# A change to a kernel

A Trainium2 kernel in Tile. Each change is traced through the code before it is run; then its result is given, and at the end why.

## The inputs

From the reference program:

~~~python
D_MODEL = 1024
BATCH = 1
SEQ = 512
DEPTH = 2
HEAD_DIM = 64
ATTN_HEADS = 8
ATTN_KV_HEADS = 2
ATTN_GROUP = ATTN_HEADS // ATTN_KV_HEADS
WINDOW = 128
ATTN_BLOCK = 128
ROPE_THETA = 10000.0
RET_HEADS = 4
RET_DK = 64
RET_DV = 64
RET_CHUNK = 128
GLA_HEADS = 4
GLA_DK = 32
GLA_DV = 64
GLA_CHUNK = 64
GLA_GATE_RANK = 16
GLA_GATE_NORMALIZER = 16.0
EPS = 1e-6
ATTN_W = ATTN_HEADS * HEAD_DIM
RET_W = RET_HEADS * RET_DV
GLA_W = GLA_HEADS * GLA_DV
D_MIX = ATTN_W + RET_W + GLA_W
IN_SIZES = (
    ATTN_HEADS * HEAD_DIM, ATTN_KV_HEADS * HEAD_DIM, ATTN_KV_HEADS * HEAD_DIM, ATTN_W,
    RET_HEADS * RET_DK, RET_HEADS * RET_DK, RET_HEADS * RET_DV, RET_W,
    GLA_HEADS * GLA_DK, GLA_HEADS * GLA_DK, GLA_HEADS * GLA_DV, GLA_W,
    GLA_GATE_RANK,
)
D_IN = sum(IN_SIZES)
IN_SPLITS = [int(s) for s in np.cumsum(IN_SIZES)[:-1]]
GRID_W = 64
CTX_LEN = 256
Q_BLOCK = 128
NEG_INF = -1e30
A_Q_HEADS = 8
A_KV_HEADS = 2
A_GROUP = A_Q_HEADS // A_KV_HEADS
B_HEADS = 8
def setup_inputs(seed=0):
    out = dict(first_inputs(seed))
    for name, value in second_inputs(seed + 1).items():
        if name != "x":
            out[name + "_2"] = value
    return out
def setup_inputs(seed=0):
    import zlib
    import numpy as np
    out = dict(_drawn_inputs(seed))
    spreads = {}
    factors = {'b_mod': 2.86,
     'pre_norm_gain': 3.553,
     'post_norm_gain': 6.371,
     'attn_sinks': 8.0,
     'gla_gate_b': 8.0,
     'gla_norm_gain': 8.0,
     'ev_sink_2': 8.0,
     'ev_q_norm_2': 6.237,
     'od_qk_norm_2': 8.0,
     'od_lambda_2': 8.0,
     'od_subln_2': 2.746}
    for name, (base, spread) in spreads.items():
        noise = np.random.default_rng([zlib.crc32(name.encode()), seed]).standard_normal(out[name].shape)
        drawn = base * np.exp(spread * noise) if base else spread * noise
        out[name] = __import__('jax').numpy.asarray(drawn.astype(out[name].dtype))
    for name, factor in factors.items():
        out[name] = (out[name] * factor).astype(out[name].dtype)
    return out
~~~

## The kernel

This version passes the check below. Parts that the changes do not touch are left out, as marked.

~~~python
import math
from contextlib import ExitStack
from functools import partial
import numpy as np
import concourse.bass as bass
import concourse.tile as tile
from concourse import mybir
from concourse._compat import with_exitstack
F32 = mybir.dt.float32
F32R = mybir.dt.float32r
I32 = mybir.dt.int32
U8 = mybir.dt.uint8
# ... lines 13 to 19 left out
S = 512
NT = S // 128
CL = 256
NCT = CL // 128
TK = S + CL
# ... lines 25 to 28 left out
O1 = dict(zip("aq ak av ag rq rk rv rg gq gk gv gg ga".split(),
# ... lines 30 to 35 left out
def heads(off, hs, rows, width=64):
    return np.concatenate([off + h * width + rows for h in hs])
def _block1_cols():
# ... lines 39 to 49 left out
    tm = [np.r_[o["gv"] + r(256), o["ga"] + r(16)], np.r_[o["rv"] + r(256), o["av"] + r(128)]]
# ... lines 51 to 67 left out
def _units(w, idx):
    k = w.shape[0] // 128
# ... lines 70 to 72 left out
def _modw(w):
    k, c = w.shape
# ... lines 75 to 77 left out
def _xt(x):
    return x.reshape(x.shape[-2], KD, 128).transpose(2, 1, 0)
# ... lines 80 to 88 left out
def _consts():
# ... lines 90 to 114 left out
    blk = np.zeros((128, 2), np.float32)
    blk[:64, 0] = 1
    blk[64:, 1] = 1
# ... lines 118 to 120 left out
    c["blk"] = np.c_[blk, blk4, np.ones((128, 1))].astype(np.float32)
# ... lines 122 to 129 left out
    ph = np.repeat([math.pi / 2, 0.0], 64).astype(np.float32)
    c["freq"] = np.c_[f, ph].astype(np.float32)
# ... lines 132 to 147 left out
class Net:
# ... lines 149 to 153 left out
        self.ps = p("psum", space=PSUM)
# ... lines 155 to 163 left out
    def tl(self, pool, shape, dt, tag, bufs):
        return pool.tile(shape, dt, tag=tag, bufs=bufs, name=self.name(tag))
    def pg(self, shape, dt=F32):
        return self.tl(self.sb, shape, dt, "pg", 10)
    def rp(self, shape, dt=F32):
        return self.tl(self.sb, shape, dt, "rp", 9)
    def sm(self, shape, dt=F32):
        return self.tl(self.sb, shape, dt, "sm", 24)
    def area(self, pool, name, **bufs):
        return lambda kind, shape, dt=F32: self.tl(pool, shape, dt, name + kind, bufs[kind])
    def bank(self, shape, tag="b"):
        return self.tl(self.ps, shape, F32, tag, 2)
# ... lines 176 to 181 left out
    def new_h(self, T, pool=None):
        if T == S:
            return tuple(self.tl(self.sb, [128, KD, T], F32R, t, 1) for t in ("hh", "hl"))
        t = self.tl(self.sb if pool is None else pool, [128, 2, KD, T], F32R, "hh" if pool is None else "hc", 1)
        return t[:, 0], t[:, 1]
    def const(self, name, shape, dt=F32, src=None):
        t = self.cp.tile(shape, dt, tag=name, name=name)
        self.nc.sync.dma_start(t, self.I[name] if src is None else src)
        return t
    def const_r(self, t, shape, name):
        r = self.cp.tile(shape, F32R, tag=name, name=name)
        self.nc.vector.tensor_copy(r, t)
        return r
    def scr(self, shape, name):
        return self.dr.tile(shape, F32, tag=name, name=name)
    def weave(self, *streams, until=False):
        live = [[g, n, 0] for g, n in streams]
        first, result = live[0], None
        while live:
            s = min(live, key=lambda s: s[2] / s[1])
            try:
                next(s[0])
                s[2] += 1
            except StopIteration as e:
                live.remove(s)
                if s is first:
                    result = e.value
                    if until:
                        break
            self.tick()
        return result
# ... lines 213 to 218 left out
    def tick(self):
        if self.bg is None:
            return
        self.due += self.rate
        while self.due >= 1 and self.bg is not None:
            self.due -= 1
            if next(self.bg, self) is self:
                self.bg = None
    def drain(self):
        if self.bg is not None:
# ... lines 229 to 233 left out
    def mm(self, out, lhsT, rhs, start, stop):
        self.nc.tensor.matmul(out, lhsT, rhs, start=start, stop=stop)
    def mms(self, out, pairs):
        for i, (a, b) in enumerate(pairs):
            self.mm(out, a, b, i == 0, i == len(pairs) - 1)
    def lo(self, out, src, hi, scale=1.0, eng="pool"):
        if scale == 1.0 and eng == "pool":
            self.nc.gpsimd.tensor_sub(out, src, hi)
        else:
            self.nc.vector.scalar_tensor_tensor(out, src, scale, hi, op0=ALU.mult, op1=ALU.subtract)
    def split(self, src, hi, lo, scale=1.0, eng="pool"):
        if scale == 1.0:
            self.nc.scalar.copy(hi, src)
# ... lines 247 to 251 left out
    def weights(self, src, n):
# ... lines 253 to 257 left out
        nc.scalar.copy(hi[:, :n], raw[:, :n])
# ... lines 259 to 262 left out
    def dense(self, src, h, T, ks=range(KD), tag="d"):
        hi, lo = self.weights(src, len(ks) * 128)
        ps = self.bank([128, T], tag)
        pairs = []
        for i, k in enumerate(ks):
            w = slice(i * 128, i * 128 + 128)
            pairs += [(hi[:, w], h[0][:, k, :]), (hi[:, w], h[1][:, k, :])]
        for i, k in enumerate(ks):
# ... lines 271 to 273 left out
    def dense_tok(self, src, h, T, n, per):
# ... lines 275 to 277 left out
        for k0 in range(0, KD, per):
            m = min(per, KD - k0)
            hi, lo = self.weights(src[:, k0:k0 + m, :].rearrange("p k c -> p (k c)"), m * n)
            for t in range(nt):
                tok = slice(t * 128, t * 128 + 128)
                for i in range(m):
                    w = slice(i * n, i * n + n)
                    k = k0 + i
                    self.mm(views[t], h[0][:, k, tok], hi[:, w], k == 0, False)
                    self.mm(views[t], h[1][:, k, tok], hi[:, w], False, False)
                    self.mm(views[t], h[0][:, k, tok], lo[:, w], False, k == KD - 1)
        return views
    def three(self, ps, w, hs):
        pairs = []
        for (wh, wl), (hh, hl) in zip(w, hs):
# ... lines 293 to 310 stand in the diff
        nc.gpsimd.tensor_tensor(r, ms, self.mhalf[:, None, :].to_broadcast([128, nt, n]), op=ALU.pow)
        return r
    def spread(self, cols, T, reps=None):
        nt = T // 128
        ps = self.bank([128, T])
        if reps is None:
            src = lambda t: cols[:, t, :].to_broadcast([128, 128])
        else:
            n = 128 // reps
            rep = self.rp([128, nt, n, reps])
            self.nc.vector.tensor_copy(rep, cols[:, :, :, None].to_broadcast([128, nt, n, reps]))
            src = lambda t: rep[:, t].rearrange("p a b -> p (a b)")
        for t in range(nt):
            self.nc.tensor.transpose(ps[:, t * 128:t * 128 + 128], src(t), self.ident)
        return ps
    def square(self, x, T):
        sq = self.rp([128, T])
        self.nc.scalar.activation(sq, x, AF.Square)
        return sq
    def square_sums(self, xs, T):
        out = []
        for i, x in enumerate(xs):
# ... lines 333 to 338 left out
    def rstd(self, sq, T, width=D):
        r = self.spread(self.rstd_cols(sq, T, None, width), T)
        o = self.rp([128, T])
        self.nc.scalar.copy(o, r)
# ... lines 343 to 351 left out
    def prenorm_steps(self, x, T, gain, shift, pool=None):
        nc = self.nc
        n = x.shape[1]
        r = self.rstd(self.square_sums([x[:, k, :] for k in range(n)], T), T)
        h = self.new_h(T, pool)
        for k in range(n):
            t = self.rp([128, T])
            nc.vector.scalar_tensor_tensor(t, x[:, k, :], gain[:, k:k + 1], r, op0=ALU.mult, op1=ALU.mult)
            if k % 2:
                nc.scalar.activation(h[0][:, k, :], t, AF.Identity, bias=shift[:, k:k + 1])
                nc.vector.scalar_tensor_tensor(h[1][:, k, :], t, shift[:, k:k + 1], h[0][:, k, :],
                                               op0=ALU.add, op1=ALU.subtract)
# ... lines 364 to 378 left out
    def boundary(self, y, ysq, xsrc, gain, nxt, xdst):
        nc = self.nc
        with self.phase("x") as ph:
            x = ph.tile([128, KD, S], F32, name=self.name("x"))
# ... lines 383 to 385 left out
            if y is not None:
                yield from self.postnorm_steps(x, y, ysq, S, gain)
            if xdst is not None:
# ... lines 389 to 391 left out
            if nxt is not None:
                return (yield from self.prenorm_steps(x, S, *nxt))
    def proj(self, f, ps, y, sq, T, first=True, last=True):
        nc = self.nc
        dst = y[f // 4][:, f % 4, :]
        if first:
            nc.scalar.copy(dst, ps)
        else:
            nc.vector.tensor_add(dst, ps, dst)
        if not last:
            return None
        if sq is None:
            return self.square(dst, T)
        t = self.square(dst, T)
        nc.gpsimd.tensor_add(sq, sq, t)
        return sq
    def silu_vec(self, src, name):
        nc = self.nc
        v = self.const(name, [128, KD], src=src)
        t = self.sm([128, KD])
        nc.scalar.activation(t, v, AF.Tanh, scale=0.5)
        nc.vector.scalar_tensor_tensor(t, t, 1.0, v, op0=ALU.add, op1=ALU.mult)
        nc.vector.tensor_scalar(v, t, 0.5, None, op0=ALU.mult)
        return v
    def mods_new(self, bias, groups, vecs, name):
        cp = self.common
        outs = [cp.tile([128, n * KD], F32, tag=f"{name}{i}", name=f"{name}{i}") for i, (_, n) in enumerate(vecs)]
        b = cp.tile([128, groups * KD], F32, tag=name + "b", name=name + "b")
        self.nc.sync.dma_start(b, bias)
        return outs, b, vecs
    def mods(self, m, wsrc, groups):
        nc = self.nc
        outs, b, vecs = m
        for g in groups:
            use = [i for i, (_, n) in enumerate(vecs) if g < n]
            for half in range(2):
                acc = {i: self.tl(self.sb, [128, 512], F32, "wm", 2) for i in use}
                for k in range(KD):
# ... lines 430 to 432 left out
                    for i in use:
# ... lines 434 to 436 left out
                        else:
                            nc.vector.scalar_tensor_tensor(acc[i], raw, v, acc[i], op0=ALU.mult, op1=ALU.add)
                for i in use:
                    ps = self.bank([128, 4])
                    for f in range(4):
                        self.mm(ps[:, f:f + 1], acc[i][:, f * 128:f * 128 + 128], self.ones_col, True, True)
                    w = slice(g * KD + half * 4, g * KD + half * 4 + 4)
                    nc.vector.tensor_add(outs[i][:, w], ps, b[:, w])
    def gain1(self, gain, scale, name):
        t = self.common.tile([128, KD], F32, tag=name, name=name)
        self.nc.vector.scalar_tensor_tensor(t, scale, 1.0, gain, op0=ALU.add, op1=ALU.mult)
# ... lines 448 to 452 left out
    def rope(self, f1, f2, tab, T, scale=1.0):
        nc = self.nc
        out = []
        if tab is None:
# ... lines 457 to 477 left out
    def rope_both(self, x, tab, T):
        nc = self.nc
        hi, m = self.rp([128, T], F32R), self.rp([128, T])
        if tab is None:
# ... lines 482 to 492 left out
    def put(self, dst, src):
        self.nc.sync.dma_start(dst, src if src.dtype == F32 else src.bitcast(F32))
    def get(self, dst, src):
        self.nc.sync.dma_start(dst.bitcast(F32), src)
    def q_put(self, scr, pieces, h0, n=4, r=32):
        for xi, parts in enumerate(pieces):
            for hl, t in enumerate(parts):
                o = hl * 2 * r + xi * r
                self.put(scr[o:o + r, h0:h0 + n, :].rearrange("r h t -> h r t"), t)
    def k_put(self, scr, pieces, h0, c0, T, n=4):
        for xi, parts in enumerate(pieces):
            for hl, t in enumerate(parts):
                dst = scr[hl, xi * 32:xi * 32 + 32, h0:h0 + n, c0:c0 + T]
                self.put(dst.rearrange("r h t -> h r t"), t)
    def k_put_both(self, scr, parts, c0, T):
        for hl, t in enumerate(parts):
            for xi in range(2):
                dst = scr[hl, xi * 32:xi * 32 + 32, 0:2, c0:c0 + T]
                self.put(dst.rearrange("r h t -> h r t"), t[xi * 64:xi * 64 + 64])
    def k_get(self, at, scr, h, c0, T):
        out = []
        for hl in range(2):
            t = at("k", [128, T], F32R)
            for d in range(2):
                self.get(t[d * 64:d * 64 + 64], scr[hl, :, h, c0:c0 + T])
            out.append(t)
        return out
    def q_get(self, at, scr, h, T):
        t = at("q", [128, T], F32R)
        self.get(t, scr[:, h, :])
        return t
    def vsplit(self, ps, heads):
        t = self.tl(self.vp, [128, heads, 2, 64], F32R, f"v{heads}", 4)
# ... lines 526 to 532 stand in the diff
        nm = self.sm([128, n])
        sums = self.sm([128, n, 2])
        if packed:
            nc.vector.reduce_max(nm, sp, axis=AX.X, negate=True)
            if sink is not None:
                nc.vector.scalar_tensor_tensor(nm, sink, -1.0, nm, op0=ALU.mult, op1=ALU.min)
        P = []
        for m in range(n):
            s = sp[:, m, :] if packed else sp[m]()
            c = nm[:, m:m + 1]
            if not packed:
                nc.vector.reduce_max(c, s, axis=AX.X, negate=True)
                if sink is not None:
                    nc.vector.scalar_tensor_tensor(c, sink[:, m:m + 1], -1.0, c, op0=ALU.mult, op1=ALU.min)
            p = at("p", [128, s.shape[-1]])
            nc.scalar.activation(p, s, AF.Exp, bias=c, accum_out=sums[:, m, 0:1])
            P.append(p)
        r = self.sm([128, n])
        if sink is not None:
            nc.vector.tensor_add(nm, nm, sink)
            nc.scalar.activation(sums[:, :, 1], nm, AF.Exp)
            nc.vector.tensor_add(r, sums[:, :, 0], sums[:, :, 1])
# ... lines 555 to 564 stand in the diff
        o = self.bank([128, n], "d")
        for kt, key in kts:
            pt = self.bank([128, n])
            for m in range(len(P)):
                nc.tensor.transpose(pt[:, m * 128:m * 128 + 128], P[m][:, kt * 128:kt * 128 + 128], self.ident)
            hl = self.pg([128, n], F32R), self.pg([128, n], F32R)
            self.split_ps(pt, *hl)
            vs = vpairs(key)
# ... lines 573 to 590 stand in the diff
        nc.scalar.activation(t, ps, AF.Tanh, scale=0.5)
        nc.vector.scalar_tensor_tensor(t, t, 1.0, ps, op0=ALU.add, op1=ALU.mult)
        return t
    def headnorm(self, o, gain=None):
        nc = self.nc
        cols = self.rstd_cols([self.square(x, S) for x in o], S, self.blk[:, 0:2], 64)
        for i, x in enumerate(o):
            r = self.spread(cols[:, :, 2 * i:2 * i + 2], S, 64)
            if gain is None:
# ... lines 600 to 602 left out
    def split_o(self, o, T, pool=None):
# ... lines 604 to 607 left out
    def out_proj(self, wsrc, h, T, out=None):
        y, sq = self.oy(T), None
# ... lines 610 to 614 left out
    def result(self, g):
        return self.weave((g, 1))
    def angles(self):
        nc, I = self.nc, self.I
        new = lambda dt=F32: self.pg([128, S], dt)
        pi_ = new(I32)
        nc.sync.dma_start(pi_, I["positions"].to_broadcast([128, S]))
# ... lines 622 to 627 left out
        for unit, bits, parts in ((two_pi * 4096, 7, 5), (two_pi, 8, 4)):
# ... lines 629 to 632 left out
            for i in range(parts):
# ... lines 634 to 636 left out
                nc.vector.scalar_tensor_tensor(a, k, -c, a, op0=ALU.mult, op1=ALU.add)
        nc.vector.tensor_scalar(a, a, fr[:, 1:2], None, op0=ALU.add)
# ... lines 639 to 647 left out
    def load_angles(self, tab):
        out = []
        for i, t in enumerate(tab):
# ... lines 651 to 662 left out
    def gla(self, q, k, gv, ga, l, o, ph):
        nc = self.nc
        gw, gb = self.gw[l], self.gb[l]
        lg = self.bank([128, NT, 128])
        for t in range(NT):
            self.mm(lg[:, t, :], ga[:, t * 128:t * 128 + 128], gw, True, False)
            self.mm(lg[:, t, :], self.ones_row, gb, False, True)
        e = self.pg([128, NT, 128])
# ... lines 671 to 673 left out
        nc.vector.scalar_tensor_tensor(e, lg, 0.0, e, op0=ALU.min, op1=ALU.subtract)
        la = [self.tl(ph, [128, NT, 128], F32R, f"la{i}", 1) for i in range(2)]
        self.split(e, *la, 1.0 / 16.0)
        acc = self.tl(self.sb, [128, 4, S], F32, "oy", 2)
        A = [acc[:, t, :].rearrange("p (h i) -> p h i", h=4) for t in range(NT)]
        for t in range(NT):
            nc.gpsimd.memset(A[t], 0.0)
        HT = 2
        qblk = [[self.tl(ph, [128, HT, 4, 128], F32R, f"qb{i}{j}", 1) for i in range(2)] for j in range(2)]
# ... lines 683 to 686 left out
        tot = self.sm([128, 2])
        fx = self.tl(ph, [128, 2, 128], F32, "fx", 1)
        def factors(p):
            f = self.tl(ph, [128, NT, 3, 128], F32, "f", 2)
# ... lines 691 to 705 left out
        def level(zk, zq):
            kh, kl = self.pg([128, N2], F32R), self.pg([128, N2], F32R)
            self.split(zk, kh, kl)
            qb = qblk[count[0] % 2]
            count[0] += 1
            for h in range(4):
# ... lines 712 to 714 left out
                else:
                    nc.scalar.copy(qb[0][r, :, h, :], v4(zq[r]))
                self.lo(qb[1][r, :, h, :], v4(zq[r]), qb[0][r, :, h, :], eng="dve" if h % 2 else "pool")
            return kh, kl, qb
        def pair(lv, jk, jq):
            kh, kl, qb = lv
# ... lines 721 to 723 left out
            self.mms(fl(ps), [(kh[:, c], fl(qb[0][:, jq])), (kh[:, c], fl(qb[1][:, jq])), (kl[:, c], fl(qb[0][:, jq]))])
            return ps
        def prod(parts):
            z = self.pg([128, N2])
# ... lines 728 to 733 left out
        for lvl in (7, 0, 1, 2, 3, 4, 5, 6):
            if lvl < 7 and lvl % 3 == 0:
                f = factors(lvl // 3)
            m = self.gla_mask[:, lvl, None, :].to_broadcast([128, 4, 128])
            for t0 in range(0, NT, HT):
# ... lines 739 to 755 left out
        for jt in range(NT):
            for i0 in range(jt - jt % 2, NT, 2):
                its = range(max(i0, jt), i0 + 2)
                n = len(its) * 128
                hl = [self.tl(ph, [128, 4, n], F32R, "A", 2) for _ in range(2)]
                for x, it in enumerate(its):
# ... lines 762 to 768 left out
                for h in range(4):
                    v = gv[jt][:, h].rearrange("p a d -> p (a d)")
                    for i in range(2):
                        self.mm(acc[h // 2][:, h % 2, q0:q0 + n], v, hl[i][:, h, :],
                                jt == 0 and i0 == 0 and i == 0, jt == NT - 1 and i == 1)
                yield
        for h in range(4):
            self.halves(acc[h // 2][:, h % 2, :], [(o[h // 2][64 * (h % 2):64 * (h % 2) + 64], lambda a: a)], S)
    def retention(self, at, qscr, kscr, rv, o):
        nc = self.nc
        for h in range(4):
            q, k = self.q_get(at, qscr, h, S), self.k_get(at, kscr, h, 0, S)
# ... lines 781 to 783 left out
            for jt in range(NT):
# ... lines 785 to 788 left out
                p = self.pg([128, n])
                nc.vector.tensor_tensor(p, ps, dec[:, :n], op=ALU.mult)
                hi, lo = self.pg([128, n], F32R), self.pg([128, n], F32R)
                self.split(p, hi, lo)
                w = rv[jt][:, h].rearrange("p a d -> p (a d)")
                self.mm(acc[:, jt * 128:], w, hi, jt == 0, False)
                self.mm(acc[:, jt * 128:], w, lo, False, jt == NT - 1)
            self.halves(acc, [(o[h // 2][64 * (h % 2):64 * (h % 2) + 64], lambda a: a)], S)
            yield
    def window1(self, at, qscr, kscr, av, sink, o):
        for g in range(2):
            kh, kl = self.k_get(at, kscr, g, 0, S)
            q = [self.q_get(at, qscr, 4 * g + m, S) for m in range(4)]
            for b in range(NT):
                sp = self.wide().rearrange("p a (c n) -> p (a c) n", c=2)
                k0 = max(b - 1, 0) * 128
                kc = slice(k0, k0 + 256)
                for m in range(4):
                    qq = q[m][:, b * 128:b * 128 + 128]
# ... lines 808 to 817 stand in the diff
        fm = lambda i, tag="d": self.dense(I["w_in"][l, i].rearrange("p k c -> p (k c)"), h, S, tag=tag)
        ob = self.tl(self.sb, [128, 4, S], F32, "oy", 2)
        og, orr = [ob[:, 2], ob[:, 3]], [ob[:, 0], ob[:, 1]]
        rq, rk = self.scr([128, 4, S], f"rq{l}"), self.scr([2, 64, 4, S], f"rk{l}")
        aq, ak = self.scr([128, 8, S], f"aq{l}"), self.scr([2, 64, 2, S], f"ak{l}")
        gates = self.scr([128, KD, S], f"gate{l}")
        rv, av = [], []
        def project():
            tab = self.load_angles(self.rtab)
            self.q_put(rq, self.rope(partial(fm, 2), partial(fm, 3), tab, S), 0)
            yield
            self.k_put(rk, self.rope(partial(fm, 4), partial(fm, 5), tab, S), 0, 0, S)
# ... lines 830 to 833 left out
            for g in range(2):
                self.q_put(aq, self.rope(partial(fm, 7 + 2 * g), partial(fm, 8 + 2 * g), tab, S, 0.125), 4 * g)
# ... lines 836 to 843 left out
        with self.phase("gla") as ph:
            q, k = (self.tl(ph, [128, S], F32, "q", 2) for _ in range(2))
            nc.scalar.activation(q, fm(0), AF.Copy, scale=32 ** -0.5)
            nc.scalar.copy(k, fm(1))
            gv, ga = [], []
            for v in self.dense_tok(I["w_tok_a"][l], h, S, 272, 3):
                gv.append(self.vsplit(v[:, 0:256], 4))
                t = self.sm([128, 16])
                nc.scalar.copy(t, v[:, 256:272])
                ga.append(t)
            gt = self.bank([16, S])
            for t in range(NT):
                nc.tensor.transpose(gt[:, t * 128:t * 128 + 128], ga[t], self.ident)
            gaT = self.pg([16, S])
            nc.scalar.copy(gaT, gt)
            self.weave((self.gla(q, k, gv, gaT, l, og, ph), 22), (project(), 14))
        self.headnorm(og, self.gla_gain[:, l:l + 1])
        oa = self.tl(self.sb, [128, 4, S], F32, "oy", 2)
        with self.phase("mix") as ph:
            ra = self.area(ph, "r", k=4, q=4)
            wa = self.area(ph, "w", k=3, q=7, p=12)
            self.weave((self.retention(ra, rq, rk, rv, orr), 4),
# ... lines 866 to 868 left out
        with self.phase("gate") as ph:
            for k in (6, 7, 4, 5, 0, 1, 2, 3):
                g = self.tl(ph, [128, S], F32, "g", 4)
# ... lines 872 to 876 left out
    def setup(self):
# ... lines 878 to 880 left out
        self.blk = self.const("blk", [128, 7])
        self.ones_col = self.blk[:, 6:7]
# ... lines 883 to 892 left out
    def setup1(self):
# ... lines 894 to 896 left out
        for p in range(2):
            t = self.pg([128, 4, 128])
# ... lines 899 to 901 left out
        for p in range(3):
            t = self.pg([128, 3, 128])
            nc.sync.dma_start(t, I["gla_w"][:, 3 * p:3 * p + 3])
            nc.vector.tensor_copy(self.gla_w[:, 3 * p:3 * p + 3], t)
        t = self.pg([128, 2, 256])
        nc.sync.dma_start(t, I["amask"])
        self.amask = self.const_r(t, [128, 2, 256], "amask_r")
        self.sink1 = self.const("sink1", [128, 16], src=I["attn_sinks"].to_broadcast([128, 16]))
# ... lines 910 to 920 left out
    def setup2(self):
        nc, I = self.nc, self.I
        self.cp = self.common
        t = self.pg([128, 384])
        nc.sync.dma_start(t, I["bmask"])
        self.bmask = self.const_r(t, [128, 384], "bmask_r")
        self.sink2 = self.const("sink2", [128, 8], src=I["ev_sink"].to_broadcast([128, 8]))
# ... lines 928 to 932 left out
        lp = self.pg([128, 4, 64])
        nc.sync.dma_start(lp, I["od_lambda"].to_broadcast([128, 256]))
        pr = self.pg([128, 2, 64])
        nc.vector.tensor_tensor(pr, lp[:, 0::2, :], lp[:, 1::2, :], op=ALU.mult)
        sm = self.sm([128, 2])
        nc.vector.reduce_sum(sm, pr, axis=AX.X)
        nc.scalar.activation(sm, sm, AF.Exp)
        self.lam = self.cp.tile([128, 1], F32, name="lam")
        nc.vector.tensor_sub(self.lam, sm[:, 0:1], sm[:, 1:2])
        nc.vector.tensor_scalar(self.lam, self.lam, LAM_INIT, None, op0=ALU.add)
        self.eka = self.scr([2, 64, 2, TK], "eka")
        self.ekn = self.scr([2, 64, 8, TK], "ekn")
        self.ekp = self.scr([2, 32, TK], "ekp")
        self.evb = self.scr([128, TK // 128, 8, 128], "evb")
        self.okc = self.scr([2, 64, 2, TK], "okc")
        self.okd = self.scr([2, 64, 8, TK], "okd")
        self.ovc = self.scr([128, TK // 128, 2, 128], "ovc")
        self.ovd = self.scr([128, TK // 128, 2, 4, 128], "ovd")
    def vtrans(self, ps, T):
        nc = self.nc
        v = self.rp([128, T])
        nc.scalar.copy(v, ps)
# ... lines 955 to 964 left out
    def latent(self, fs, T, gains):
        nc = self.nc
        xs = []
        for f in fs:
            x = self.rp([128, T])
            nc.scalar.copy(x, f())
# ... lines 971 to 973 left out
        for i, (x, g) in enumerate(zip(xs, gains)):
# ... lines 975 to 979 left out
    def even_project(self, h, T, c0, rope):
# ... lines 981 to 984 left out
        sc = dict(q=self.scr([128, 8, T], "eq" + tag), qn=self.scr([128, 8, T], "eqn" + tag),
                  qp=self.scr([64, 8, T], "eqp" + tag))
        va = []
        def window():
# ... lines 989 to 991 left out
            for g in range(2):
                self.q_put(sc["q"], self.rope(partial(fm, 1 + 2 * g), partial(fm, 2 + 2 * g), tab, T, 0.125), 4 * g)
# ... lines 994 to 996 left out
        def latent():
            (ck,) = self.latent([partial(fm, 6)], T, [self.mla_gain[:, 2:3]])
            hi, lo = self.weights(I["ev_w_ukv"], 1024)
            for i in range(4):
# ... lines 1001 to 1004 left out
                for hl, p in enumerate(parts):
# ... lines 1006 to 1029 left out
            for hl, p in enumerate((hi, lo)):
                self.put(self.ekp[hl, :, c0:c0 + T], p)
            yield
            cq = self.latent([partial(fm, 7), partial(fm, 8)], T, [self.mla_gain[:, 0:1], self.mla_gain[:, 1:2]])
# ... lines 1034 to 1040 left out
            for i in range(4):
                parts = self.rp([128, T], F32R), self.rp([128, T])
                self.split_ps(up(*w, i), *parts, sb)
                for hl, p in enumerate(parts):
                    self.put(sc["qn"][hl * 64:hl * 64 + 64, 2 * i:2 * i + 2, :].rearrange("r h t -> h r t"), p)
            yield
            w = self.weights(src[:, 1024:], 512)
            self.q_put(sc["qp"], self.rope(partial(up, *w, 0), partial(up, *w, 1), tab, T, sb), 0, 8, 16)
            yield
        return sc, va, window, latent
    def even_window(self, at, qs, va, vac, o):
        for g in range(2):
            kh, kl = self.k_get(at, self.eka, g, 0, TK)
            q = [self.q_get(at, qs, 4 * g + m, S) for m in range(4)]
            for b in range(NT):
                t0, t1 = max(b - 1, 0), min(b + 1, NT - 1)
                n = (t1 - t0 + 1) * 128
                loc = slice(CL + t0 * 128, CL + t0 * 128 + n)
                mask = self.bmask[:, 128 if b == 0 else 0:][:, :n]
                def score(m):
                    w = self.wide()
                    qq = q[m][:, b * 128:b * 128 + 128]
                    self.mms(w[:, 0, 512 - n:], [(qq, kh[:, loc]), (qq, kl[:, loc]), (self.ident_r, mask)])
# ... lines 1064 to 1073 stand in the diff
            kh, kl = self.k_get(at, self.eka, g, 0, CL)
            q = [self.q_get(at, qs, 4 * g + m, CL) for m in range(4)]
            for b in range(NCT):
                sp = self.wide().rearrange("p a (c n) -> p (a c) n", c=2)
                for m in range(4):
# ... lines 1079 to 1088 stand in the diff
        for c in range(0, K, 512):
            e = min(c + 512, K)
            self.mms(w[:, c // 512, :e - c], [(q, k[:, c:e]) for q, k in pairs])
        return w.rearrange("p a c -> p (a c)")[:, :K]
    def even_latent(self, at, sc, T, K, o):
        nt = T // 128
        kp = at("kp", [128, K], F32R)
        for i in range(4):
            self.get(kp[32 * i:32 * i + 32], self.ekp[i // 2, :, :K])
        for hd in range(8):
            kh, kl = self.k_get(at, self.ekn, hd, 0, K)
            qn = self.q_get(at, sc["qn"], hd, T)
            qp = at("q", [128, T], F32R)
            for d in range(2):
                self.get(qp[d * 64:d * 64 + 64], sc["qp"][:, hd, :])
            v = at("v", [128, K // 128, 128], F32R)
            self.get(v, self.evb[:, :K // 128, hd, :])
            def score(t):
                tok = slice(t * 128, t * 128 + 128)
# ... lines 1108 to 1116 stand in the diff
        xs, sq = [], []
        for f in fs:
            x = self.rp([128, T])
# ... lines 1120 to 1127 stand in the diff
    def qknorm_both(self, ps, T, gain):
        nc = self.nc
        nt = T // 128
        x = self.rp([128, T])
        nc.scalar.copy(x, ps)
        cols = self.rstd_cols([self.square(x, T)], T, self.blkk, 64)
        rep = self.rp([128, nt, 2, 2, 32])
        for i in range(2):
            nc.vector.tensor_copy(rep[:, :, i], cols[:, :, :, None].to_broadcast([128, nt, 2, 32]))
# ... lines 1137 to 1141 left out
    def odd_project(self, h, T, c0, rope):
# ... lines 1143 to 1147 left out
        sc = dict(c=self.scr([128, 8, T], "oqc"), d=self.scr([128, 8, T], "oqd")) if rope else None
        def diff(i):
            self.k_put(self.okd, self.rope(partial(fm, 1 + 2 * i), partial(fm, 2 + 2 * i), tab, T), 4 * i, c0, T)
            yield
            if rope:
                self.q_put(sc["d"], self.rope(partial(fm, 5 + 2 * i), partial(fm, 6 + 2 * i), tab, T, 0.125), 4 * i)
                yield
            for t, v in enumerate(self.dense_tok(I["od_w_tok"][i], h, T, 320, 3)):
                hl = self.rp([128, 2, 2, 128], F32R)
                src = v[:, 0:256].rearrange("p (h d) -> p h d", h=2)
                self.split_ps(src, hl[:, 0], hl[:, 1])
                self.put(self.ovd[:, c0 // 128 + t, :, 2 * i:2 * i + 2, :].rearrange("p a h d -> p a (h d)"),
                         hl.rearrange("p a h d -> p a (h d)"))
                vc = self.rp([128, 2, 64], F32R)
                self.split_ps(v[:, 256:320], vc[:, 0], vc[:, 1])
                self.put(self.ovc[:, c0 // 128 + t, i, :], vc.rearrange("p a d -> p (a d)"))
            yield
        def gqa():
            self.k_put_both(self.okc, self.rope_both(self.qknorm_both(fm(0), T, g[:, 4:5]), tab, T), c0, T)
            yield
            if rope:
                for i in range(2):
                    n = self.qknorm([partial(fm, 9 + 2 * i), partial(fm, 10 + 2 * i)], T, [g[:, 0:1], g[:, 1:2]])
                    self.q_put(sc["c"], self.rope(lambda: n[0], lambda: n[1], tab, T, 0.125), 4 * i)
                    yield
        return sc, diff, gqa
    def odd_gqa(self, at, qs, o):
        for g in range(2):
            kh, kl = self.k_get(at, self.okc, g, 0, TK)
            v = at("v", [128, TK // 128, 128], F32R)
            self.get(v, self.ovc[:, :, g, :])
            q = [self.q_get(at, qs, 4 * g + m, S) for m in range(4)]
# ... lines 1180 to 1189 stand in the diff
        for h in heads:
            k = [self.k_get(at, self.okd, 2 * h + j, 0, TK) for j in range(2)]
            q = [self.q_get(at, qs, 2 * h + j, S) for j in range(2)]
            v = [at("v", [128, TK // 128, 128], F32R) for _ in range(2)]
# ... lines 1194 to 1212 stand in the diff
    def ffn(self, l, h, T, hid_new):
        nc, I = self.nc, self.I
        wi, wo = I["ffn_w_in"], I["ffn_w_out"]
        y, sq = self.oy(T), None
        for gi, (j0, n) in enumerate(HGROUPS):
            hid = hid_new()
            for j in range(n):
                g = self.silu2(self.dense(wi[l, j0 + j].rearrange("p k c -> p (k c)"), h, T, tag="d"), T)
                pu = self.dense(wi[l, NFH + j0 + j].rearrange("p k c -> p (k c)"), h, T, tag="b")
# ... lines 1222 to 1229 left out
    def mods2(self, l, m, mc):
# ... lines 1231 to 1239 left out
        return pack(m, 6, "x"), pack(mc, mc.shape[1] // KD, "y")
    def run(self):
# ... lines 1242 to 1260 left out
        with self.phase("c2") as self.c2:
# ... lines 1262 to 1265 left out
            with self.phase("evp") as self.vp:
                with self.phase("ctx") as ph:
                    y, sq = self.result(self.out_proj(I["w_out"][1], h, S))
                    hc = self.prenorm(xc, CL, *mc[0], pool=ph)
                    scc, vac, winc, latc = self.even_project(hc, CL, 0, False)
                    h = self.weave((self.boundary(y, sq, x1, self.post_mod1(1), m[0], x2), 18),
                                   (self.chain(winc(), latc()), 8))
                oc = self.oy(CL)
                sc, va, win, lat = self.even_project(h, S, CL, True)
                with self.phase("ctxa") as ph:
                    at = self.area(ph, "c", kp=1, k=4, q=8, v=2, p=8)
                    self.weave((self.chain(self.even_ctx_window(at, scc["q"], vac, oc[0]),
                                           self.even_latent(at, scc, CL, CL, oc[1])), 20),
# ... lines 1279 to 1285 stand in the diff
                    yc, sqc = yield from self.out_proj(I["ev_w_out"], self.split_o(oc, CL, cf), CL)
                    self.postnorm(xc, yc, sqc, CL, mc[1])
                    hc = self.prenorm(xc, CL, *mc[2], pool=cf)
                    yield
                    def hid():
                        t = self.tl(cf, [128, 2, KD, CL], F32R, "hid", 1)
                        return t[:, 0], t[:, 1]
                    yc, sqc = yield from self.ffn(0, hc, CL, hid)
                    self.postnorm(xc, yc, sqc, CL, mc[3])
                rest = context()
                with self.phase("lat") as ph:
                    at = self.area(ph, "e", kp=1, k=2, q=2, v=1, p=4)
                    self.weave((self.even_latent(at, sc, S, TK, o[1]), 16), (rest, 45), until=True)
                y, sq = self.result(self.out_proj(I["ev_w_out"], self.split_o(o, S), S))
                h = self.weave((self.boundary(y, sq, x2, m[1], m[2], x3), 18), (rest, 12))
            self.background(self.mods(ada[1], I["ada_w"][1], (1, 0, 2, 4, 3, 5)), 2.2)
            with self.phase("ffn") as ph:
                hid = lambda: [self.tl(ph, [128, KD, S], F32R, "hid", 2) for _ in range(2)]
                y, sq = self.result(self.ffn(0, h, S, hid))
            self.drain()
            g2 = m[3]
            m, mc = self.mods2(1, *ada[1][0])
            with self.phase("ctx") as self.vp:
                hc = self.prenorm(xc, CL, *mc[0], pool=self.vp)
                _, diff, gqa = self.odd_project(hc, CL, 0, False)
                h = self.weave((self.boundary(y, sq, x3, g2, m[0], x4), 18),
                               (self.chain(diff(0), diff(1), gqa()), 8))
        with self.phase("odd") as ph:
# ... lines 1314 to 1324 stand in the diff
            hid = lambda: [self.tl(ph, [128, KD, S], F32R, "hid", 2) for _ in range(2)]
            y, sq = self.result(self.ffn(1, h, S, hid))
        self.result(self.boundary(y, sq, x1, m[3], None, self.out))
def _layout(a):
    f1, (ta, tb) = _block1_cols()
    sq = np.arange(D).reshape(KD, 128)
    fo, to = _odd_cols()
    uq = [np.concatenate([96 * h + np.arange(64) for h in (2 * i, 2 * i + 1)]) for i in range(4)]
# ... lines 1333 to 1373 left out
def kernel(**inputs):
# ... lines 1375 to 1378 left out
    I = {k: nc.dram_tensor(f"in_{k}", v.shape, mybir.dt.from_np(v.dtype), kind="ExternalInput").ap()
# ... lines 1380 to 1386 left out
~~~

## The check

Each version is built for the chip and then run in the instruction-level simulator with its race detector on. The run must end, and the outputs must be finite and agree with the reference within bounds. A version can fail by a data race, a semaphore race, a deadlock, NaN or inf, wrong values, a read of memory that it has not written, or a refusal by the build. The simulator fills memory that was never written with NaN and refuses most reads of bytes that still belong to an earlier tile. Tile gives a tile its slot at its first write; tiles of one tag take their slots in the order in which the code first writes them, while other ready work may be reordered; a deadlock over slots is found when the kernel is built.

## Change 1, to the kernel above

~~~diff
--- before.py
+++ after.py
@@ -293,18 +293,17 @@
             pairs += [(wh, hh), (wh, hl), (wl, hh)]
         self.mms(ps, pairs)
         return ps
-    def rstd_cols(self, sq_tiles, T, groups, width):
+    def rstd_cols(self, sq_tiles, T, groups, width, add=False):
         nc = self.nc
         nt = T // 128
-        per = 1 if groups is None else groups.shape[-1]
-        n = per * (len(sq_tiles) if groups is not None else 1)
+        groups, add = (self.ones_col, True) if groups is None else (groups, add)
+        per, m = groups.shape[-1], len(sq_tiles)
+        n = per if add else per * m
         ps = self.bank([128, nt, n])
-        rhs = self.ones_col if groups is None else groups
         for t in range(nt):
             for i, sq in enumerate(sq_tiles):
-                o = ps[:, t, :] if groups is None else ps[:, t, i * per:(i + 1) * per]
-                first, last = (i == 0, i == len(sq_tiles) - 1) if groups is None else (True, True)
-                self.mm(o, sq[:, t * 128:t * 128 + 128], rhs, first, last)
+                o = ps[:, t, :] if add else ps[:, t, i * per:(i + 1) * per]
+                self.mm(o, sq[:, t * 128:t * 128 + 128], groups, i == 0 or not add, i == m - 1 or not add)
         ms = self.sm([128, nt, n])
         nc.vector.tensor_scalar(ms, ps, 1.0 / width, EPS, op0=ALU.mult, op1=ALU.add)
         r = self.sm([128, nt, n])
@@ -526,7 +525,7 @@
         src = ps.rearrange("p (h d) -> p h d", d=64)
         self.split_ps(src, t[:, :, 0, :], t[:, :, 1, :])
         return t
-    def softmax(self, at, sp, sink=None):
+    def softmax(self, at, sp, sink=None, want_sums=False):
         nc = self.nc
         packed = not isinstance(sp, list)
         n = sp.shape[1] if packed else len(sp)
@@ -555,10 +554,7 @@
             nc.vector.reciprocal(r, r)
         else:
             nc.vector.reciprocal(r, sums[:, :, 0])
-        return P, r
-    def norm_p(self, P, r):
-        for m, p in enumerate(P):
-            self.nc.gpsimd.tensor_tensor(p, p, r[:, m:m + 1].to_broadcast(p.shape), op=ALU.mult)
+        return (P, r, sums) if want_sums else (P, r)
     def pv(self, P, kts, vpairs):
         nc = self.nc
         n = len(P) * 128
@@ -573,18 +569,25 @@
             for i, (v, part) in enumerate(vs):
                 self.mm(o, v, hl[part], kt == kts[0][0] and i == 0, kt == kts[-1][0] and i == len(vs) - 1)
         return o
-    def halves(self, ps, dst, T):
+    def halves(self, ps, dst, T, r=None):
         nc = self.nc
         t = self.pg([64, T])
         nc.scalar.copy(t, ps[64:128])
+        if r is None:
+            for d, sel in dst:
+                nc.vector.tensor_add(d, sel(ps[0:64]), sel(t))
+            return
+        rs = self.pg([64, T])
+        nc.scalar.copy(rs, self.spread(r[:, :, None], T)[0:64])
+        nc.vector.tensor_add(t, ps[0:64], t)
         for d, sel in dst:
-            nc.vector.tensor_add(d, sel(ps[0:64]), sel(t))
-    def heads_out(self, ps, o, g, b):
+            nc.gpsimd.tensor_tensor(d, sel(t), sel(rs), op=ALU.mult)
+    def heads_out(self, ps, o, g, b, r):
         dst = []
         for par in range(2):
             d = o[64 * par:64 * par + 64, 2 * g:2 * g + 2, b * 128:b * 128 + 128]
             dst.append((d, lambda a, par=par: a.rearrange("p (m q) -> p m q", m=4)[:, par::2, :]))
-        self.halves(ps, dst, 512)
+        self.halves(ps, dst, 512, r)
     def silu2(self, ps, T):
         nc = self.nc
         t = self.rp([128, T])
@@ -808,10 +811,9 @@
                     self.mms(sp[:, m, :], [(qq, kh[:, kc]), (qq, kl[:, kc]),
                                            (self.ident_r, self.amask[:, min(b, 1), :])])
                 P, r = self.softmax(at, sp, sink[:, 4 * g:4 * g + 4])
-                self.norm_p(P, r)
                 kts = [(0, 0)] if b == 0 else [(0, b - 1), (1, b)]
                 ps = self.pv(P, kts, lambda t: [(av[t][:, g].rearrange("p a d -> p (a d)"), i) for i in range(2)])
-                self.heads_out(ps, o, g, b)
+                self.heads_out(ps, o, g, b, r)
                 yield
     def layer1(self, l, h):
         nc, I = self.nc, self.I
@@ -1064,10 +1066,9 @@
                     self.mms(w[:, 1, :CL], [(qq, kh[:, :CL]), (qq, kl[:, :CL])])
                     return w.rearrange("p a c -> p (a c)")[:, 512 - n:512 + CL]
                 P, r = self.softmax(at, [partial(score, m) for m in range(4)], self.sink2[:, 4 * g:4 * g + 4])
-                self.norm_p(P, r)
                 kts = [(i, va[t0 + i]) for i in range(n // 128)] + [(n // 128 + i, vac[i]) for i in range(NCT)]
                 ps = self.pv(P, kts, lambda v: [(v[:, g].rearrange("p a d -> p (a d)"), i) for i in range(2)])
-                self.heads_out(ps, o, g, b)
+                self.heads_out(ps, o, g, b, r)
                 yield
     def even_ctx_window(self, at, qs, vac, o):
         for g in range(2):
@@ -1079,10 +1080,9 @@
                     qq = q[m][:, b * 128:b * 128 + 128]
                     self.mms(sp[:, m, :], [(qq, kh), (qq, kl)])
                 P, r = self.softmax(at, sp, self.sink2[:, 4 * g:4 * g + 4])
-                self.norm_p(P, r)
                 ps = self.pv(P, [(i, vac[i]) for i in range(NCT)],
                              lambda v: [(v[:, g].rearrange("p a d -> p (a d)"), i) for i in range(2)])
-                self.heads_out(ps, o, g, b)
+                self.heads_out(ps, o, g, b, r)
                 yield
     def scores(self, pairs, K):
         w = self.wide()
@@ -1108,9 +1108,8 @@
                 return self.scores([(qn[:, tok], kh), (qn[:, tok], kl), (qp[:, tok], kp)], K)
             P, r = self.softmax(at, [partial(score, t) for t in range(nt)])
             yield
-            self.norm_p(P, r)
             ps = self.pv(P, [(i, i) for i in range(K // 128)], lambda i: [(v[:, i, :], a) for a in range(2)])
-            self.halves(ps, [(o[64 * (hd % 2):64 * (hd % 2) + 64, hd // 2, :], lambda a: a)], T)
+            self.halves(ps, [(o[64 * (hd % 2):64 * (hd % 2) + 64, hd // 2, :], lambda a: a)], T, r)
             yield
     def qknorm(self, fs, T, gains):
         nc = self.nc
@@ -1120,8 +1119,7 @@
             nc.scalar.copy(x, f())
             xs.append(x)
             sq.append(self.square(x, T))
-        nc.gpsimd.tensor_add(sq[0], sq[0], sq[1])
-        r = self.spread(self.rstd_cols([sq[0]], T, self.blk[:, 2:6], 64), T, 32)
+        r = self.spread(self.rstd_cols(sq, T, self.blk[:, 2:6], 64, True), T, 32)
         for x, g in zip(xs, gains):
             nc.vector.scalar_tensor_tensor(x, x, g, r, op0=ALU.mult, op1=ALU.mult)
         return xs
@@ -1180,10 +1178,9 @@
             for b in range(NT):
                 score = lambda m: self.scores([(q[m][:, b * 128:b * 128 + 128], k) for k in (kh, kl)], TK)
                 P, r = self.softmax(at, [partial(score, m) for m in range(4)])
-                self.norm_p(P, r)
                 ps = self.pv(P, [(i, i) for i in range(TK // 128)],
                              lambda i: [(v[:, i, :], a) for a in range(2)])
-                self.heads_out(ps, o, g, b)
+                self.heads_out(ps, o, g, b, r)
                 yield
     def odd_diff(self, at, qs, o, heads):
         nc = self.nc
@@ -1194,19 +1191,23 @@
             for a in range(2):
                 self.get(v[a], self.ovd[:, :, a, h, :])
             A = []
+            rn = self.sm([128, NT])
             for t in range(NT):
                 tok = slice(t * 128, t * 128 + 128)
                 score = lambda j: self.scores([(q[j][:, tok], kk) for kk in k[j]], TK)
-                P, r = self.softmax(at, [partial(score, j) for j in range(2)])
-                nc.vector.tensor_tensor(r[:, 1:2], r[:, 1:2], self.lam, op=ALU.mult)
-                self.norm_p([P[1]], r[:, 1:2])
-                nc.vector.scalar_tensor_tensor(P[0], P[0], r[:, 0:1], P[1], op0=ALU.mult, op1=ALU.subtract)
+                P, r, sums = self.softmax(at, [partial(score, j) for j in range(2)], want_sums=True)
+                nc.vector.tensor_scalar(rn[:, t:t + 1], r[:, 0:1], -1.0, None, op0=ALU.mult)
+                c = self.sm([128, 1])
+                nc.vector.tensor_scalar(c, sums[:, 0, 0:1], r[:, 1:2], self.lam, op0=ALU.mult, op1=ALU.mult)
+                nc.vector.scalar_tensor_tensor(P[0], P[1], c, P[0], op0=ALU.mult, op1=ALU.subtract)
                 A.append(P[0])
                 yield
             ps = self.pv(A, [(i, i) for i in range(TK // 128)],
                          lambda i: [(v[0][:, i, :], 0), (v[0][:, i, :], 1), (v[1][:, i, :], 0)])
             x = self.pg([128, S])
-            nc.scalar.copy(x, ps)
+            rs = self.pg([128, S])
+            nc.scalar.copy(rs, self.spread(rn[:, :, None], S))
+            nc.vector.tensor_tensor(x, ps, rs, op=ALU.mult)
             r = self.rstd([self.square(x, S)], S, 128)
             nc.vector.scalar_tensor_tensor(o[:, h, :], x, self.subln, r, op0=ALU.mult, op1=ALU.mult)
             yield
@@ -1279,7 +1280,7 @@
                                (win(), 4))
                 o = self.oy(S)
                 with self.phase("win") as ph:
-                    at = self.area(ph, "e", k=2, q=6, p=6)
+                    at = self.area(ph, "e", k=2, q=5, p=8)
                     self.weave((self.even_window(at, sc["q"], va, vac, o[0]), 8), (lat(), 7))
             with self.phase("cf") as cf:
                 def context():
@@ -1314,11 +1315,11 @@
             self.vp = ph
             o = self.oy(S)
             sc, diff, gqa = self.odd_project(h, S, CL, True)
-            at = self.area(ph, "o", k=4, q=5, v=2, p=8)
+            at = self.area(ph, "o", k=4, q=6, v=2, p=8)
             self.steps(diff(0))
-            self.weave((self.odd_diff(at, sc["d"], o[1], (0, 1)), 10), (diff(1), 3))
-            self.weave((self.odd_diff(at, sc["d"], o[1], (2, 3)), 10), (gqa(), 3))
-            self.weave((self.odd_gqa(at, sc["c"], o[0]), 8))
+            self.weave((self.odd_diff(at, sc["d"], o[1], (0, 1)), 10), (gqa(), 3))
+            self.weave((self.odd_gqa(at, sc["c"], o[0]), 8), (diff(1), 3))
+            self.weave((self.odd_diff(at, sc["d"], o[1], (2, 3)), 10))
         y, sq = self.result(self.out_proj(I["od_w_out"], self.split_o(o, S), S))
         h = self.result(self.boundary(y, sq, x4, m[1], m[2], x1))
         with self.phase("ffn") as ph:
~~~

### Trace

1. The diff, hunk by hunk.
 - `rstd_cols`: new `add`; `groups=None` becomes `self.ones_col`; PSUM `ps` of tag "b".
 - `softmax`: optional third return `sums`. `norm_p` is deleted.
 - `halves`: takes `r`; adds `rs` (tag "pg"), a `spread` bank (tag "b") and a GpSimd multiply. `heads_out` passes `r`.
 - `window1`, `even_window`, `even_ctx_window`, `even_latent`, `odd_gqa`: P stays unnormalised and `r` goes to the output.
 - `qknorm`: two squares accumulated in PSUM instead of a GpSimd add.
 - `odd_diff`: new `rn`, `c` (tag "sm") and `rs` (tag "pg").
 - Area counts: win q 6 to 5, p 6 to 8; odd q 5 to 6.
 - Odd phase: the three weaves pair their streams differently.

2. `rstd_cols`. With `groups=None`, `per=1`, `m=len(sq_tiles)`, `n=1`; `start` is `i == 0` and `stop` is `i == m - 1`, as before. For `headnorm`, per=2, m=2, n=4, every matmul is start and stop at columns 0:2 or 2:4. For `qknorm`, `blk[:, 2:6]` gives per=4, m=2, add, n=4: at t=0 the first matmul starts and the second accumulates, then t=1 starts. Could the start at t=1 clear a group that is still open? The group of t=0 took its last matmul first, and the Trainium skill's PSUM page says that a start clears bits, not data, and that matmuls complete in program order. The sums stand.

3. `spread(r[:, :, None], T)`. For T=512, r is [128,4] and nt=4; for t=0, `cols[:, 0, :]` is [128,1], broadcast to [128,128] and transposed, so column q of every row holds r[q,0]. The last, t=3, fills columns 384:512. `pv` puts P[m] at columns m*128, so head m meets r[:, m]. In `even_latent` with T=256, two P tiles and r [128,2] match nt=2. The layout agrees.

4. `halves` body. ScalarE writes `t` from `ps[64:128]`, ScalarE writes `rs` from the bank's rows 0:64, VectorE does `tensor_add(t, ps[0:64], t)` with one PSUM input, and GpSimd multiplies SBUF `sel(t)` by SBUF `sel(rs)`. No PSUM operand reaches GpSimd. Is its output at partitions 64:128 from inputs at 0:64 legal? The skill says each core works on its own 16 partitions and does not state a rule on differing start partitions; this stays an unproved risk, not a finding. All these are tile accesses, so Tile orders them.

5. Slots for `halves`. `o` is in tag "d", `pt` and the spread in tag "b" with 2 slots. Can the spread wait for ever? The `pt` tiles are freed by `split_ps` into "pg" and the spread bank by the copy to `rs`. With `t`, `rs` and the `hl` pairs, "pg" holds short-lived tiles whose readers depend at most on the next "pg" write in this code, against 10 slots. No cycle shows.

6. `odd_diff` algebra. `c = sums0 * r1 * lam`, `P[0] = P[1]*c - P[0]`, `rn = -r0`. The product is `(P1*lam*sums0/sums1 - P0) * (-1/sums0) = P0/sums0 - lam*P1/sums1`, the former value. `sums[:, 0, 0:1]` and `r[:, 1:2]` are [128,1] fp32, and `sums[:, :, 0]` is written by `accum_out` for both j. `rn` is first written at t=0, column 0; columns 1 to 3 follow at t=1 to 3, before `spread`. Between its first write and its read stand c, then three trips of nm, sums, r, c: 13 "sm" tiles, plus a few from the woven stream, against 24 slots. This is satisfied.

7. Area counts. `even_window` holds four q of a group plus one spare; p=8 holds four per block twice. Growth per partition is at most 2*2560 - 2048 = 3072 bytes in the win phase and 2048 in the odd phase. The totals cannot be formed from the printed lines.

8. The weaves: what does each stream read from the other? `odd_diff` (0,1) reads `okd` heads 0 to 3, `sc["d"]` heads 0 to 3 and `ovd` h 0 and 1; `diff(0)` writes all of them and is run first by `self.steps(diff(0))`. `odd_diff` (2,3) comes after both weaves, so `diff(1)` has ended. These two are in order.

9. `odd_gqa` now runs with `diff(1)`. It reads `okc` and `sc["c"]`, written by `gqa()` in the first weave, and also `self.get(v, self.ovc[:, :, g, :])`. Who writes `ovc`? Not `gqa`: the writer is in `diff(i)`: `self.put(self.ovc[:, c0 // 128 + t, i, :], ...)`. So g=0 needs `diff(0)`, but g=1 needs `diff(1)`. In `diff(1)` this put stands in the third piece, after the yields that follow `k_put` and `q_put`.

10. Does that third piece run before g=1? `weave` takes the smallest s[2]/s[1]; a tie goes to the first stream. A = `odd_gqa`, weight 8; B = `diff(1)`, weight 3.
 - 0 and 0: A1, A at 0.125.
 - B1, B at 0.333.
 - A2 at 0.25, A3 at 0.375.
 - B2, B at 0.667.
 - A4 at 0.5, where g=0, b=3 yields.
 - A at 0.5 is below 0.667: A5. This resumes after b=3, enters g=1 and issues the `ovc[:, :, 1, :]` load.
 - A6 at 0.75, then B3 writes `ovc[:, 2:6, 1, :]`.
The load precedes the write in the code.

11. Are those bytes written by anything earlier? The context call has c0=0 and T=256, so its `diff(1)` wrote t slots 0 and 1. Slots 2 to 5 (c0//128 = 2, T=512) are written only by B3. `ovc` has its own tag in `scr`, and no other printed line writes it. Tile's dependencies follow code order, so the later put waits behind the load rather than the reverse. The load takes 4 of 6 token slots of head group 1 unwritten, on every schedule.

12. Weighing. The read before write of `ovc` for g=1 is certain; the GpSimd partition shift in `halves` is only unproved. The bytes were never written and hold NaN fill, which would flow through `pv` for four heads if the read itself were not refused. The forecast is a read of never-written memory, met at the g=1 load or at its first use; a report as NaN is the nearby alternative.

Verdict before the run: it reads memory that it has not written, or goes out of bounds (chance of passing: 4 in 100).

### Result

The version produced NaN or inf.

~~~text
NonfiniteError: ovc_6779 has 65536 nan elements, 66.66666666666666%
~~~

## Trying a fix

Steps 9 to 11 found it: one `ovc[:, :, 1, :]` load covers 128·6·128 = 98304 elements, of which slots 2 to 5 are 65536, the message's 66.67%. The third piece of `diff(1)` must come before the fifth step of `odd_gqa`.

~~~diff
--- before.py
+++ after.py
@@ -1319,5 +1319,5 @@
             self.steps(diff(0))
             self.weave((self.odd_diff(at, sc["d"], o[1], (0, 1)), 10), (gqa(), 3))
-            self.weave((self.odd_gqa(at, sc["c"], o[0]), 8), (diff(1), 3))
+            self.weave((self.odd_gqa(at, sc["c"], o[0]), 8), (diff(1), 6))
             self.weave((self.odd_diff(at, sc["d"], o[1], (2, 3)), 10))
         y, sq = self.result(self.out_proj(I["od_w_out"], self.split_o(o, S), S))
~~~

With weight 6 the order is A1, B1, A2, B2, A3, B3, then A4 and A5. The write of group 1 thus precedes its load in the code, and Tile orders the load behind it. The pairing stays. New risks are a slot cycle from the closer interleaving, and a wrong value or race in `odd_gqa` or `odd_diff` that the NaN hid. The even phase has already exercised `halves`, which weighs towards a pass. Chance of passing: 85 in 100.

The patched version passed the check.

The run confirms that moving the third piece of `diff(1)` ahead of A5 clears the NaN, and the build found no slot cycle; the patched version was not run on a chip. It cures the fault and keeps the change's pairing. The order rests on the weights 8 and 6, not on an explicit dependency. With all of `diff(1)`'s pieces issued by then, group 1 no longer has projection work issued beside it.

## Why change 1 failed

Tile takes its dependencies from the order in which the code is traced, so a load waits only for puts that the trace has already met; a later put waits behind the load instead. The load line of `odd_gqa` also stands in the passing kernel. There the first weave ran `diff(1)` to its end before `odd_gqa` began. A chip would be harmed (not run): the load would fetch whatever DRAM held, corrupting four heads.

The trace in hindsight. Steps 9 to 11 decided it, and they hold. Step 12 and the verdict forecast a report of never-written memory first and NaN only second, and NaN is what was reported.

Recounted: A5 comes before B3; 13 "sm" tiles in step 6; growth of 3072 and 2048 bytes in step 7.

Step 4's doubt is about `halves` writing partitions 64:128 from inputs at 0:64 on GpSimd. The patched version leaves it alone and passes, so build and simulator accept it. Cores are counted from the operand's start partition, and no chip run settles the rest. Step 7's total rested on left-out lines; the pass shows that the areas fit.

To carry over. When a change re-pairs woven streams, list for each load which generator writes that very index, and step the weave's ratios to see whether that piece is issued before the load.
